# A change to a kernel

A Trainium2 kernel in Tile. Each change is traced through the code before it is run; then its result is given, and at the end why.

## The reference

~~~python
import numpy as np
def setup_inputs():
    batch, heads, seq, dim = 8, 12, 512, 64
    return {
        "Q": np.random.randn(batch, heads, seq, dim).astype(np.float32),
        "K": np.random.randn(batch, heads, seq, dim).astype(np.float32),
        "V": np.random.randn(batch, heads, seq, dim).astype(np.float32),
    }
def reference(Q: np.ndarray, K: np.ndarray, V: np.ndarray) -> np.ndarray:
    Q_feat = np.maximum(0, Q)
    K_feat = np.maximum(0, K)
    KV = np.einsum('bhkd,bhkv->bhdv', K_feat, V)
    K_sum = np.sum(K_feat, axis=2)
    numerator = np.einsum('bhqd,bhdv->bhqv', Q_feat, KV)
    denominator = np.einsum('bhqd,bhd->bhq', Q_feat, K_sum)
    return (numerator / (denominator[:, :, :, None] + 1e-10)).astype(np.float32)
import numpy as _np_drawn
_drawn = setup_inputs
def setup_inputs():
    _np_drawn.random.seed(103631162)
    return _drawn()
~~~

## The kernel

This version passes the check below.

~~~python
from concourse import mybir
import concourse.bass as bass
import concourse.tile as tile
def kernel_body(
    tc: tile.TileContext,
    Q: bass.AP,
    K: bass.AP,
    V: bass.AP,
    out: bass.AP,
):
    nc = tc.nc
    B, H, S, D = Q.shape
    assert D == 64
    P = 128
    D1, D4 = D + 1, D + 4
    R = S * 4 // P
    RQ = 2 * R
    U = RQ // 2
    NO = B * H // 8
    assert NO * 8 == B * H and R == 16
    RING = 6
    NOUT = 9
    FETCH = 128
    RUNS = (1,) * 11
    HEAD = 4
    fp32 = mybir.dt.float32
    bf16 = mybir.dt.bfloat16
    Act = mybir.ActivationFunctionType
    Alu = mybir.AluOpType
    PE, PL, VE, AC, SP = nc.tensor, nc.gpsimd, nc.vector, nc.scalar, nc.sync
    def view(X):
        return X.rearrange("b h s d -> (b h s d)").rearrange("(n p f) -> n p f", p=P, f=RQ * D)
    Qr, Kr, Vr, Or = view(Q), view(K), view(V), view(out)
    def sb(name, shape, dt):
        return nc.alloc_sbuf_tensor(name, shape, dt)[:]
    handles = []
    def sems(*names):
        new = [nc.alloc_semaphore(n) for n in names]
        handles.extend(new)
        return new
    ident = sb("ident", [P, P], bf16)
    ident32 = sb("ident32", [P, P], fp32)
    mask_k = sb("mask_k", [P, 2], fp32)
    mask_v = sb("mask_v", [P, 2], fp32)
    mask_h = sb("mask_h", [P, 8, 2], fp32)
    k_all = sb("k_all", [P, RING, RQ, D], bf16)
    v_all = sb("v_all", [P, RING, RQ, D], bf16)
    q_all = sb("q_all", [P, RING + 1, U * P], bf16)
    o_sb = [sb(f"o_sb{i}", [P, RQ, D], fp32) for i in range(NOUT)]
    k8, v8 = o_sb[0], o_sb[1]
    q_sb = sb("q_sb", [P, U, P], bf16)
    qt_sb = sb("qt_sb", [P, U, P], bf16)
    kf = [sb(f"kf{i}", [P, R, 2, D], bf16) for i in range(2)]
    vo = [sb(f"vo{i}", [P, R, 2, D4], bf16) for i in range(2)]
    kvd = sb("kvd", [P, 8, 2 * D1], bf16)
    ot = sb("ot", [P, U, 8, 16], fp32)
    own = sb("own", [P, U, 8, 2], fp32)
    den = sb("den", [P, RQ], fp32)
    rec = [sb(f"rec{i}", [P, RQ], fp32) for i in range(2)]
    ps_kv = nc.alloc_psum_tensor("ps_kv", [P, 2, 512], fp32)[:]
    ps_q = [nc.alloc_psum_tensor(f"ps_q{i}", [P, 512], fp32)[:] for i in range(2)]
    ps_o = [nc.alloc_psum_tensor(f"ps_o{i}", [P, 1024], fp32)[:] for i in range(2)]
    ps_den = ps_q[1][:, 0:256].rearrange("p (u h c) -> p u h c", u=U, h=8)
    ID, STG, PR0, PR1, DEN, NRM0, NRM1, DV = sems(
        "id", "stg", "pr0", "pr1", "den", "nrm0", "nrm1", "dv")
    VC, KVD, OT = sems("vc", "kvd", "ot")
    CQ0, CQ1, CK0, CK1, CB0, CB1, CD, CO0, CO1 = sems(
        "cq0", "cq1", "ck0", "ck1", "cb0", "cb1", "cd", "co0", "co1")
    landed = {}
    ALL, LAST, FIN = sems("all", "last", "fin")
    stored = [sems(f"st{o}")[0] if o + NOUT < NO else ALL if o < NO - 2 else LAST for o in range(NO)]
    def land(name):
        landed[name], = sems(name)
        return landed[name]
    def at_line(eng):
        eng.addr_align(FETCH, offset=0, max_nops=0)
    def hold(eng):
        eng.wait_ge(ALL, 16 * (NOUT - 2))
        eng.wait_ge(LAST, 32)
        eng.sem_inc(FIN, 1)
    with tc.tile_critical(no_gpsimd_drain=True):
        SP.dma_start(out=k8.rearrange("p r d -> p (r d)"), in_=Kr[0]).then_inc(land("k0"), 16)
        AC.dma_start(out=v8.rearrange("p r d -> p (r d)"), in_=Vr[0]).then_inc(land("v0"), 16)
    tc.close()
    tc.compile()
    for eng in (PL, AC, VE):
        at_line(eng)
    PL.dma_start(out=q_all[:, RING], in_=Qr[0], single_packet=True).then_inc(land("q0"), 16)
    run_of = {0: 0}
    def slot(o):
        return (o - 1) % RING if o > 0 else RING
    def load(o, n):
        last, to = o + n - 1 - RING, slot(o)
        for X, tile_, c, freed in ((Kr, k_all, "k", [PR1]), (Vr, v_all, "v", [VC, PR1]), (Qr, q_all, "q", [STG])):
            if last > 0:
                for s in freed:
                    PL.wait_ge(s, last + 1)
            t = tile_ if c == "q" else tile_.rearrange("p n r d -> p n (r d)")
            PL.dma_start(out=t[:, to:to + n], in_=X[o:o + n].rearrange("n p f -> p n f"),
                         single_packet=True).then_inc(land(f"{c}{o}"), 16)
        for i in range(o, o + n):
            run_of[i] = o
    def store(eng, o):
        eng.wait_ge(NRM1, o + 2)
        kw = {"single_packet": True} if eng is PL else {}
        eng.dma_start(out=Or[o], in_=o_sb[(o + 2) % NOUT].rearrange("p r d -> p (r d)"), **kw).then_inc(stored[o], 16)
    PL.memset(ident, 0.0).then_inc(ID, 1)
    PL.wait_ge(ID, 1)
    PL.affine_select(out=ident, in_=ident, compare_op=Alu.not_equal, fill=1.0, base=0,
                     pattern=[[-1, P]], channel_multiplier=1).then_inc(ID, 1)
    o, done = 1, 0
    for n in RUNS:
        while done < o + n - 1 - RING - HEAD + 1:
            store(PL, done)
            done += 1
        load(o, n)
        o += n
    assert o == NO
    for i in range(done, NO - 2):
        store(PL, i)
    hold(PL)
    for i in range(NO - 2, NO):
        store(SP, i)
    seen = set()
    def arrived(eng, c, o):
        s = landed[f"{c}{run_of[o]}"]
        if (eng.engine, s.num) not in seen:
            seen.add((eng.engine, s.num))
            eng.wait_ge(s, 16)
    def back(j):
        for v in range(8):
            t = PE.transpose(ps_o[j][:, P * v:P * v + P], ot[:, 8 * j + v].rearrange("p h c -> p (h c)"), ident32)
        t.then_inc((CB0, CB1)[j], 1)
    def turn(i):
        PE.wait_ge(STG, i)
        for j in range(2):
            if j:
                PE.wait_ge(DEN, i)
            dst = ps_q[j].bitcast(bf16).rearrange("p (u f) -> p u f", u=U // 2)
            for u in range(U // 2):
                t = PE.transpose(dst[:, u], q_sb[:, j * (U // 2) + u], ident)
            t.then_inc((CQ0, CQ1)[j], 1)
        for g in range(2):
            if g == 0:
                PE.wait_ge(VC, i)
            PE.wait_ge((PR0, PR1)[g], i)
            for r in range(R):
                for half in range(2):
                    rows = slice(64 * half, 64 * half + 64)
                    t = PE.matmul(ps_kv[:, half, 0:2 * (D + 2)].rearrange("p (t d) -> p t d", t=2),
                                  kf[g][rows, r].rearrange("p s d -> p (s d)"), vo[g][rows, r, :, 1:D4 - 1],
                                  start=(g == 0 and r == 0), stop=(g == 1 and r == R - 1), skip_group_check=True)
            t.then_inc((CK0, CK1)[g], 1)
        PE.wait_ge(OT, i)
        back(0)
        back(1)
        PE.wait_ge(KVD, i)
        for u in range(U):
            t = PE.matmul(ps_den[:, u], qt_sb[:, u], kvd[:, :, 0:2 * D1:2 * D1 - 1],
                          start=True, stop=True, skip_group_check=True)
        t.then_inc(CD, 1)
        q = qt_sb.rearrange("p u (h c) -> p u h c", h=8)
        for j in range(2):
            PE.wait_ge((NRM0, NRM1)[j], i)
            ps = ps_o[j].rearrange("p (h u c) -> p h u c", h=4, u=U)
            for h in range(4):
                t = PE.matmul(ps[:, h], kvd[:, 4 * j + h, 1:2 * D + 1], q[:, :, 4 * j + h, :],
                              start=True, stop=True, skip_group_check=True)
            t.then_inc((CO0, CO1)[j], 1)
    with nc.Fori(1, NO + 1, engines=bass.OrderedEngineSet([PE.engine]), head_slot={PE.engine: 0}) as i:
        turn(i)
    PE.wait_ge(OT, NO + 1)
    back(0)
    back(1)
    hold(PE)
    def v_rows(o, g):
        rows = slice(R * g, R * g + R)
        return v_all[:, slot(o), rows] if o > 0 else v8[:, rows]
    def k_rows(o, g):
        rows = slice(R * g, R * g + R)
        return k_all[:, slot(o), rows] if o > 0 else k8[:, rows]
    def v_scalar(o):
        arrived(AC, "v", o)
        if o == 0:
            AC.wait_ge(ID, 4)
        AC.activation(vo[0][:, :, 1, 2:D + 2], v_rows(o, 0), Act.Copy, scale=mask_v[:, 1:2]).then_inc(VC, 1)
    v_scalar(0)
    for o in range(NO):
        for j in range(2):
            AC.wait_ge((CQ0, CQ1)[j], o + 1)
            AC.activation(qt_sb[:, j * (U // 2):(j + 1) * (U // 2)],
                          ps_q[j].bitcast(bf16).rearrange("p (u f) -> p u f", u=U // 2), Act.Relu)
        AC.wait_ge(CK1, o + 1)
        for s in range(2):
            for c in range(2):
                t = AC.copy(
                    kvd[64 * c:64 * c + 64, s::2, c * D1:c * D1 + D1].rearrange("p (g t) d -> p g t d", t=2),
                    ps_kv[64 * s:64 * s + 64, :, 0:2 * (D + 2)].rearrange(
                        "p g (t d) -> p g t d", t=2)[:, :, :, c:c + D1])
        t.then_inc(KVD, 1)
        if o + 1 < NO:
            v_scalar(o + 1)
        for j in range(2):
            AC.wait_ge((CO0, CO1)[j], o + 1)
            t = AC.copy(ot[:, :, 4 * j:4 * j + 4],
                        ps_o[j].rearrange("p (h u c) -> p u h c", h=4, u=U))
        t.then_inc(OT, 1)
    hold(AC)
    def prep(o, g):
        arrived(VE, "k", o)
        for s in range(2):
            VE.tensor_scalar(kf[g][:, :, s, :], k_rows(o, g), scalar1=0.0,
                             scalar2=mask_k[:, s:s + 1], op0=Alu.max, op1=Alu.mult)
        arrived(VE, "v", o)
        for t in range(1 + g):
            x = VE.tensor_scalar(vo[g][:, :, t, 2:D + 2], v_rows(o, g), scalar1=mask_v[:, t:t + 1],
                                 scalar2=None, op0=Alu.mult)
        x.then_inc((PR0, PR1)[g], 1)
    def stage(o):
        arrived(VE, "q", o)
        VE.tensor_copy(q_sb.rearrange("p u f -> p (u f)"), q_all[:, slot(o)]).then_inc(STG, 1)
    def norm(o):
        dst = o_sb[(o + 2) % NOUT]
        if o >= NOUT:
            VE.wait_ge(stored[o - NOUT], 16)
        VE.wait_ge(DV, 2 * o + 2 + DV0)
        if o == NOUT - 1:
            VE.wait_ge(VC, 1)
        for j in range(2):
            rs = slice(R * j, R * j + R)
            VE.wait_ge((CB0, CB1)[j], o + 2)
            VE.tensor_tensor(dst[:, rs], ps_o[j].rearrange("p (r d) -> p r d", d=D),
                             rec[o % 2][:, rs].unsqueeze(2).to_broadcast([P, R, D]),
                             op=Alu.mult).then_inc((NRM0, NRM1)[j], 1)
    def denominators(o):
        VE.wait_ge(CD, o + 1)
        VE.scalar_tensor_tensor(
            own.rearrange("p u h c -> p u (h c)"), ps_den.rearrange("p u h c -> p u (h c)"), 1e-10,
            mask_h.rearrange("p h c -> p (h c)").unsqueeze(1).to_broadcast([P, U, 16]),
            op0=Alu.add, op1=Alu.mult).then_inc(DEN, 1)
        VE.wait_ge(DEN, o + 2)
        VE.tensor_reduce(out=den.rearrange("p (u c) -> p u c", c=2), in_=own.rearrange("p u h c -> p u c h"),
                         op=Alu.add, axis=mybir.AxisListType.X).then_inc(DV, 1)
        VE.wait_ge(DV, 2 * o + 1 + DV0)
        VE.reciprocal(rec[o % 2], den).then_inc(DV, 1)
    for t in range(2):
        VE.memset(mask_v[:, t:t + 1], 0.0)
    VE.memset(kvd.rearrange("p h d -> p (h d)").bitcast(fp32), 0.0)
    VE.memset(ot.rearrange("p u h c -> p (u h c)"), 0.0).then_inc(OT, 1)
    ones = [vo[g][:, :, :, 1:D4 - 1][:, :, :, 0:D + 2:D1] for g in range(2)]
    VE.memset(ones[0], 0.0)
    VE.memset(ones[1], 0.0).then_inc(DV, 1)
    VE.wait_ge(DV, 1)
    for t in range(2):
        for half in range(2):
            b = 64 * half + 32 * t
            VE.memset(mask_v[b:b + 32, t:t + 1], 1.0)
            for g in range(2):
                VE.memset(ones[g][b:b + 32, :, t], 1.0)
    VE.wait_ge(ID, 2)
    VE.tensor_copy(ident32, ident).then_inc(ID, 1)
    VE.wait_ge(ID, 3)
    for c in range(2):
        VE.tensor_reduce(out=mask_h[:, :, c], in_=ident32.rearrange("p (h b) -> p h b", h=8),
                         op=Alu.add, axis=mybir.AxisListType.X)
    VE.tensor_reduce(out=mask_k, in_=ident32.rearrange("p (t s b) -> p s t b", t=4, s=2),
                     op=Alu.add, axis=mybir.AxisListType.XY).then_inc(ID, 1)
    DV0 = 1
    VE.wait_ge(ID, 4)
    for s in (DEN, NRM0, NRM1):
        VE.sem_inc(s, 1)
    prep(0, 0)
    prep(0, 1)
    stage(0)
    for o in range(NO):
        if o + 1 < NO:
            VE.wait_ge(CK0, o + 1)
            prep(o + 1, 0)
            stage(o + 1)
        if o > 0:
            norm(o - 1)
        denominators(o)
        if o + 1 < NO:
            prep(o + 1, 1)
    norm(NO - 1)
    hold(VE)
    SP.wait_ge(FIN, 4)
    used = sorted(s.num for s in handles)
    assert used == list(range(used[0], used[-1] + 1))
    SP.sem_clear(range(used[0], used[-1] + 1))
_INS = ['Q', 'K', 'V']
_OUTS = [((8, 12, 512, 64), 'float32')]
def kernel(**inputs):
    import numpy as _np
    import concourse.bacc as _bacc
    import concourse.tile as _tile
    from concourse import mybir as _mybir
    from concourse.bass_utils import run_bass_kernel_spmd as _run
    nc = _bacc.Bacc("TRN2", target_bir_lowering=False, num_devices=1)
    arrays, args = {}, []
    for name in _INS:
        a = _np.ascontiguousarray(inputs[name])
        if a.dtype.kind in "iu":
            a = a.astype(_np.int64)
        arrays[f"in_{name}_dram"] = a
        args.append(nc.dram_tensor(f"in_{name}_dram", a.shape, _mybir.dt.from_np(a.dtype), kind="ExternalInput").ap())
    for i, (shape, dtype) in enumerate(_OUTS):
        dt = _mybir.dt.from_np(_np.dtype(dtype))
        args.append(nc.dram_tensor(f"out_{i}_dram", shape, dt, kind="ExternalOutput").ap())
    with _tile.TileContext(nc) as tc:
        kernel_body(tc, *args)
    r = _run(nc, [arrays], core_ids=[0])
    got = tuple(r.results[0][f"out_{i}_dram"] for i in range(len(_OUTS)))
    return got[0]
~~~

## The check

Each version is built for the chip and then run in the instruction-level simulator with its race detector on. The run must end, and the outputs must be finite and agree with the reference within bounds. A version can fail by a data race, a semaphore race, a deadlock, NaN or inf, wrong values, a read of memory that it has not written, or a refusal by the build. The simulator fills memory that was never written with NaN and refuses most reads of bytes that still belong to an earlier tile. Tile gives a tile its slot at its first write; tiles of one tag take their slots in the order in which the code first writes them, while other ready work may be reordered; a deadlock over slots is found when the kernel is built.

## Change 1, to the kernel above

~~~diff
--- before.py
+++ after.py
@@ -20,9 +20,8 @@
     assert NO * 8 == B * H and R == 16
     RING = 6
     NOUT = 9
-    FETCH = 128
-    RUNS = (1,) * 11
-    HEAD = 4
+    RUNS = (1, 1, 2, 2, 2, 1, 1, 1)
+    HEAD = 5
     fp32 = mybir.dt.float32
     bf16 = mybir.dt.bfloat16
     Act = mybir.ActivationFunctionType
@@ -51,7 +50,8 @@
     q_sb = sb("q_sb", [P, U, P], bf16)
     qt_sb = sb("qt_sb", [P, U, P], bf16)
     kf = [sb(f"kf{i}", [P, R, 2, D], bf16) for i in range(2)]
-    vo = [sb(f"vo{i}", [P, R, 2, D4], bf16) for i in range(2)]
+    vo_all = sb("vo", [P, 2, R, 2, D4], bf16)
+    vo = [vo_all[:, i] for i in range(2)]
     kvd = sb("kvd", [P, 8, 2 * D1], bf16)
     ot = sb("ot", [P, U, 8, 16], fp32)
     own = sb("own", [P, U, 8, 2], fp32)
@@ -72,19 +72,16 @@
     def land(name):
         landed[name], = sems(name)
         return landed[name]
-    def at_line(eng):
-        eng.addr_align(FETCH, offset=0, max_nops=0)
     def hold(eng):
         eng.wait_ge(ALL, 16 * (NOUT - 2))
         eng.wait_ge(LAST, 32)
         eng.sem_inc(FIN, 1)
+    PE.addr_align(256, offset=0, max_nops=0)
     with tc.tile_critical(no_gpsimd_drain=True):
         SP.dma_start(out=k8.rearrange("p r d -> p (r d)"), in_=Kr[0]).then_inc(land("k0"), 16)
         AC.dma_start(out=v8.rearrange("p r d -> p (r d)"), in_=Vr[0]).then_inc(land("v0"), 16)
     tc.close()
     tc.compile()
-    for eng in (PL, AC, VE):
-        at_line(eng)
     PL.dma_start(out=q_all[:, RING], in_=Qr[0], single_packet=True).then_inc(land("q0"), 16)
     run_of = {0: 0}
     def slot(o):
@@ -167,11 +164,8 @@
                 t = PE.matmul(ps[:, h], kvd[:, 4 * j + h, 1:2 * D + 1], q[:, :, 4 * j + h, :],
                               start=True, stop=True, skip_group_check=True)
             t.then_inc((CO0, CO1)[j], 1)
-    with nc.Fori(1, NO + 1, engines=bass.OrderedEngineSet([PE.engine]), head_slot={PE.engine: 0}) as i:
+    with PE.Fori(1, NO + 2) as i:
         turn(i)
-    PE.wait_ge(OT, NO + 1)
-    back(0)
-    back(1)
     hold(PE)
     def v_rows(o, g):
         rows = slice(R * g, R * g + R)
@@ -182,7 +176,7 @@
     def v_scalar(o):
         arrived(AC, "v", o)
         if o == 0:
-            AC.wait_ge(ID, 4)
+            AC.wait_ge(ID, 5)
         AC.activation(vo[0][:, :, 1, 2:D + 2], v_rows(o, 0), Act.Copy, scale=mask_v[:, 1:2]).then_inc(VC, 1)
     v_scalar(0)
     for o in range(NO):
@@ -205,6 +199,10 @@
             t = AC.copy(ot[:, :, 4 * j:4 * j + 4],
                         ps_o[j].rearrange("p (h u c) -> p u h c", h=4, u=U))
         t.then_inc(OT, 1)
+    AC.wait_ge(KVD, NO)
+    AC.wait_ge(VC, NO)
+    AC.sem_inc(KVD, 1)
+    AC.sem_inc(VC, 1)
     hold(AC)
     def prep(o, g):
         arrived(VE, "k", o)
@@ -243,30 +241,22 @@
                          op=Alu.add, axis=mybir.AxisListType.X).then_inc(DV, 1)
         VE.wait_ge(DV, 2 * o + 1 + DV0)
         VE.reciprocal(rec[o % 2], den).then_inc(DV, 1)
-    for t in range(2):
-        VE.memset(mask_v[:, t:t + 1], 0.0)
     VE.memset(kvd.rearrange("p h d -> p (h d)").bitcast(fp32), 0.0)
     VE.memset(ot.rearrange("p u h c -> p (u h c)"), 0.0).then_inc(OT, 1)
-    ones = [vo[g][:, :, :, 1:D4 - 1][:, :, :, 0:D + 2:D1] for g in range(2)]
-    VE.memset(ones[0], 0.0)
-    VE.memset(ones[1], 0.0).then_inc(DV, 1)
-    VE.wait_ge(DV, 1)
-    for t in range(2):
-        for half in range(2):
-            b = 64 * half + 32 * t
-            VE.memset(mask_v[b:b + 32, t:t + 1], 1.0)
-            for g in range(2):
-                VE.memset(ones[g][b:b + 32, :, t], 1.0)
     VE.wait_ge(ID, 2)
     VE.tensor_copy(ident32, ident).then_inc(ID, 1)
     VE.wait_ge(ID, 3)
-    for c in range(2):
-        VE.tensor_reduce(out=mask_h[:, :, c], in_=ident32.rearrange("p (h b) -> p h b", h=8),
-                         op=Alu.add, axis=mybir.AxisListType.X)
+    VE.tensor_reduce(out=mask_v, in_=ident32.rearrange("p (a t b) -> p t a b", a=2, t=2),
+                     op=Alu.add, axis=mybir.AxisListType.XY).then_inc(ID, 1)
     VE.tensor_reduce(out=mask_k, in_=ident32.rearrange("p (t s b) -> p s t b", t=4, s=2),
-                     op=Alu.add, axis=mybir.AxisListType.XY).then_inc(ID, 1)
-    DV0 = 1
+                     op=Alu.add, axis=mybir.AxisListType.XY)
+    VE.tensor_reduce(out=mask_h, in_=ident32.rearrange("p (h b) -> p h b", h=8).unsqueeze(2).to_broadcast([P, 8, 2, 16]),
+                     op=Alu.add, axis=mybir.AxisListType.X)
     VE.wait_ge(ID, 4)
+    VE.tensor_copy(vo_all.rearrange("p g r t d -> p (g r) t d")[:, :, :, 1:D4 - 1][:, :, :, 0:D + 2:D1],
+                   mask_v.unsqueeze(1).unsqueeze(3).to_broadcast([P, 2 * R, 2, 2])).then_inc(ID, 1)
+    DV0 = 0
+    VE.wait_ge(ID, 5)
     for s in (DEN, NRM0, NRM1):
         VE.sem_inc(s, 1)
     prep(0, 0)
@@ -282,6 +272,9 @@
         denominators(o)
         if o + 1 < NO:
             prep(o + 1, 1)
+    for s in (STG, PR0, PR1):
+        VE.wait_ge(s, NO)
+        VE.sem_inc(s, 1)
     norm(NO - 1)
     hold(VE)
     SP.wait_ge(FIN, 4)
~~~

### Trace

1. Hunks in order.
- RUNS becomes (1,1,2,2,2,1,1,1), HEAD 5: Pool load and store order, slots of k_all, v_all, q_all, landed semaphores.
- vo becomes two views of vo_all [P,2,16,2,68], the same bytes in total.
- at_line is removed; one addr_align goes on PE.
- The PE loop runs i = 1..13 with PE.Fori; the tail `wait_ge(OT, NO+1)`, back(0), back(1) is removed. Turn 13 touches ps_q, ps_kv, ps_o and all PE semaphores.
- v_scalar(0) waits ID 5.
- ACT tail: waits and increments on KVD and VC.
- mask_v, mask_k, mask_h and the ones columns are built anew; ID counts to 5; DV0 = 0.
- DVE tail: waits and increments on STG, PR0, PR1 before norm(11).

2. Loads. NO = 12, RUNS sums to 11. Runs start at o = 1,2,3,5,7,9,10,11 with slots 0, 1, 2-3, 4-5, 0-1, 2, 3, 4; none wraps past RING = 6. Does load(7,2) overwrite live slots? last = 2, so it waits PR1, VC, STG >= 3, covering octets 1 and 2. prep(2,1) raises PR1 to 3 after prep(2,0) on the FIFO DVE queue. load(9,1): last = 3, waits for 4, slot 2 held octet 3. load(11,1): last = 5, waits for 6, slot 4 held octet 5. arrived() uses run_of, so octet 4 rests on the wait already made for run 3. Closed.

3. Store order on Pool. The bound is done < o+n-11: o=7 gives -2, o=9 gives -1, o=10 gives 0, o=11 gives 1. Only store(0) precedes a load; it needs NRM1 >= 2, that is norm(0) in DVE trip 1, which needs only octets up to 2. No cycle. norm(9) waits stored[0]; norm(7) writes o_sb[0] while stores use o_sb[(o+2)%9], and octet o-9 has the same index as o. ALL receives stores 3..9, seven times 16 = 16*(NOUT-2).

4. Setup on DVE. ID: Pool memset 1, affine_select 2, tensor_copy 3, mask_v reduce 4, ones copy 5. The mask_v input "p (a t b) -> p t a b" has b = 32, so mask_v[p,t] = 1 for p in 64a+32t..+32, the pattern of the removed memsets. The ones copy writes [P,32,2,2] at columns 1 and 66 (offsets 0 and 65 of the slice 1:67) with mask_v[p,t] and waits ID 4 first. mask_h gets the same sum for both c through a step-0 dim; the operand is [P,8,2,16], partition plus three dims, like the mask_k input. The mask_k and mask_h reduces carry no increment; prep(0,0) reads mask_k after `VE.wait_ge(ID, 5)`, raised by a later instruction on the same queue. The Trainium skill, "PSUM — Partial Sum Buffer", states that the Vector queue is strict FIFO and that engine-attached increments fire on completion, so ID 5 follows both reduces. ACT reads mask_v after ID 5. The kvd memset precedes ID 3 on DVE, and ACT writes kvd only after its ID 5 wait.

5. DV. The removed memset took one DV increment and its wait with it. With DV0 = 0, denominators(0) reduces to DV 1, waits 1, reciprocal gives 2; norm(0) waits 2. For o = 11 the values are 23 and 24. Consistent.

6. Entry to turn 13. It needs STG, VC, PR0, PR1, KVD, DEN, OT, NRM0, NRM1 >= 13. Natural counts: STG, VC, PR0, PR1, KVD reach 12 and get one tail increment each; DEN is 1+12; OT is 1+12. NRM0 is 1 + (o+1) after norm(o), so 13 after norm(11), which needs CB0 >= 13; back(0) of turn 13 comes before the NRM wait, and the DVE tail increments come before norm(11). Each tail increment follows a wait for 12 on the same semaphore, so 13 is reachable by one increment only. No deadlock and no ambiguous wait here.

7. Turn 13, ps_q[0]. PE passes `PE.wait_ge(STG, 13)` and transposes into ps_q[0]. The last reader is ACT's Relu of octet 11, which precedes the copy that raises KVD to 12, and PE waited KVD >= 12 in turn 12. ps_q[1] holds ps_den, read by the scalar_tensor_tensor of denominators(11), which raises DEN to 13; `PE.wait_ge(DEN, i)` orders it. q_sb is not rewritten after stage(11).

8. Turn 13, ps_kv. The writes follow PE's KVD >= 12 wait of turn 12, which follows ACT's last read of ps_kv. kf and vo have no later writers. ACT reads nothing of ps_kv afterwards, so the junk result stays unused.

9. Turn 13, back. `PE.wait_ge(OT, 13)` follows ACT's copies out of ps_o for octet 11. The norm(10) reads of ps_o were covered by the NRM waits for 12 in turn 12. This matches the removed tail. norm(11) reads ps_o[j] after CBj >= 13.

10. Turn 13, rest. The ps_den matmuls write ps_q[1] again: the DVE read was ordered in step 7, and ACT's Relu of ps_q[1] for octet 11 preceded KVD 12. Do the final matmuls overwrite ps_o[j] while norm(11) reads it? `PE.wait_ge((NRM0, NRM1)[j], 13)` is met only by norm(11)'s tensor_tensor on ps_o[j]. ps_o[0] and ps_o[1] are separate two-bank tensors, so the write to ps_o[0] does not collide with the read of ps_o[1]. The operands of these matmuls (qt_sb, kvd) hold finite data of octet 11.

11. End of run. Turn 13 ends with `t.then_inc(CO1, 1)` on the last matmul, an increment to 13 that nobody waits for; likewise CQ0, CQ1, CK0, CK1, CD, CO0. Is it ordered before `SP.sem_clear`? The chain is hold(PE): wait ALL, wait LAST, `sem_inc(FIN, 1)`, then `SP.wait_ge(FIN, 4)`. The same PSUM page warns that a sequencer-side increment only waits for earlier instructions to be dispatched, so it can fire while a matmul is in flight. In the passing code PE's last increments were CB0 and CB1 = 13, consumed by norm(11), whose NRM1 increment gates store(11) and so LAST; every PE increment was awaited on the way to FIN.

12. In the new code the early increments of turn 13 (CQ, CK) precede back(), so CB1 = 13 covers them, as matmuls complete in program order. CD = 13, CO0 = 13 and CO1 = 13 come after back(1). The CO1 matmuls and store(11) are both released by NRM1 = 13 and run side by side. LAST = 32 says nothing of the matmuls, no engine waits on CD, CO0 or CO1 at 13, and no drain stands before the FIN increment. The author guarded the KVD, VC, STG, PR0, PR1 increments with waits, but not these. The clear is therefore unordered with three increments.

13. The alignment calls and PE.Fori: the Trainium skill does not say how they build; nothing printed shows an illegal operand.

14. Weighing. Data accesses of the extra turn are all ordered (steps 7 to 10), and the values for octets 0..11 are unchanged. The one gap is step 12: the increments of CD, CO0 and CO1 in turn 13 have no ordering edge to the final clear on any schedule, although in time the store is likely slower than four matmuls. The forecast is a semaphore race at the clear; a pass remains possible if the FIN increment is taken as following the matmuls.

Verdict before the run: it fails with a semaphore race (chance of passing: 42 in 100).

### Result

The version failed with a semaphore race.

~~~text
SemaphoreRace: SP (I-794) clears semaphore 117:cd from 13 to 0 but is not ordered after these increments of it, which may then land after it:
  PE (I-299) (incremented it to 13)
~~~

## Trying a fix

Step 12 found this: `117:cd` is CD, and PE (I-299) is the increment to 13 in turn 13, unordered with SP (I-794), `SP.sem_clear`. CO0 and CO1 at 13 share the gap. PE must await all three before `hold(PE)` increments FIN.

~~~diff
--- before.py
+++ after.py
@@ -167,4 +167,6 @@
     with PE.Fori(1, NO + 2) as i:
         turn(i)
+    for s in (CD, CO0, CO1):
+        PE.wait_ge(s, NO + 1)
     hold(PE)
     def v_rows(o, g):
~~~

Each of CD, CO0 and CO1 gets exactly 13 increments, so the three waits can be met and leave none uncounted. They precede FIN on PE, and SP clears only after FIN is 4. CQ and CK precede CB1 at 13, which norm(11) awaits on the way to LAST. The waits add no cycle, since norm(11) depends only on earlier PE work. A different fault hidden behind the clear remains the small risk. Chance of passing: 90 in 100.

The patched version passed the check.

The run confirms that awaiting `CD`, `CO0` and `CO1` at 13 on PE closes the race; it was not run on a chip. The patch cures the fault and keeps the extra trip. "PE must await all three" is too strong: matmuls complete in program order, so `CO1`, raised last, covers the other two, and the wait could also stand on SP before the clear. Neither shorter form is tested by this run.

## Why change 1 failed

Every increment must be ordered before the clear, and the message names one of `cd` that is not: turn 13 raises `CD`, `CO0` and `CO1` after `back(1)`, and nothing awaited them. The `FIN` increment does not stand in for such a wait, since an increment by the sequencer by itself, with no wait or drain behind those matmuls, marks dispatch only (the Trainium skill, "PSUM — Partial Sum Buffer"). Before the change, `back(1)` ended PE's work, and `norm(11)` awaited it.

On a chip the `CD` matmuls need nothing beyond `CB1` = 13 and `KVD` = 13, while the clear awaits the last store; a late increment would leave a semaphore nonzero and outputs intact. Whether that occurs is not run.

The trace in hindsight. Steps 11 and 12 decided it. Step 11 put `CO1` first; the message names `cd`, which steps 11 and 12 both list. Step 11 is false in "every PE increment was awaited on the way to FIN": DVE waits for `CK0` only up to 11, so its twelfth increment has no waiter of its own and is covered by ACT's wait for `CK1` at 12, which a later matmul raises. Step 6 holds: the wait for 12 keeps the tail increment from standing in for the twelfth, so only that increment can bring 13. Step 13 left `PE.Fori` and `addr_align` open; both built. The result settles the doubt of step 14: the checker does not take the `FIN` increment as following the matmuls. No second fault was named; the patched version passes with the data accesses of steps 2 to 10 unchanged.

To carry over. When a loop gains an extra trip in place of a shorter tail, list every increment of that trip and find for each an ordering on the path to the final semaphore clear: a wait for it, a wait for a later instruction of the same engine that completes in order after it, or an increment carried by a drain instruction; an increment issued by the sequencer does not by itself mark completion.
